# A change to a kernel

A Trainium2 kernel in Tile. Each change is traced through the code before it is run; then its result is given, and at the end why.

## The inputs

From the reference program:

~~~python
D_MODEL = 1024
BATCH = 1
SEQ = 512
DEPTH = 2
N_MIXERS = 2
EXPAND = 2
D_INNER = EXPAND * D_MODEL
HEAD_SIZE = 64
N_HEADS = D_INNER // HEAD_SIZE
LORA_DECAY = 64
LORA_A = 64
LORA_V = 32
N_LERP = 6
CONV_WIDTH = 3
N_RWKV = (DEPTH + 1) // 2
N_CONV = DEPTH // 2
RMS_EPS = 1e-6
GN_EPS = 64e-5
L2_EPS = 1e-12
DEPTH_2 = 1
CHUNK = 64
CONV_DIM = D_MODEL // 2
CONV_WIDTH_2 = 31
N_HEADS_2 = 8
HEAD_DIM = 64
ATT_DIM = N_HEADS_2 * HEAD_DIM
QBLOCK = 128
D_FF = ((8 * D_MODEL + 3 * 256 - 1) // (3 * 256)) * 256
EPS = 1e-6
IN_COLS = 2 * CONV_DIM + 3 * ATT_DIM + 2 * D_MODEL
_drawn_inputs = setup_inputs
def setup_inputs(seed=0):
    out = dict(first_inputs(seed))
    for name, value in second_inputs(seed + 1).items():
        if name != "x":
            out[name + "_2"] = value
    return out
def setup_inputs(seed=0):
    import zlib
    import numpy as np
    out = dict(_drawn_inputs(seed))
    spreads = {}
    factors = {'a_w1': 3.381,
     'a_w2': 3.38,
     'a_lnw': 3.843,
     'a_lnb': 3.817,
     'conv_ln_b_2': 5.103,
     'b_conv_branch_2': 2.964,
     'b_norm': 3.903}
    for name, (base, spread) in spreads.items():
        noise = np.random.default_rng([zlib.crc32(name.encode()), seed]).standard_normal(out[name].shape)
        drawn = base * np.exp(spread * noise) if base else spread * noise
        out[name] = __import__('jax').numpy.asarray(drawn.astype(out[name].dtype))
    for name, factor in factors.items():
        out[name] = (out[name] * factor).astype(out[name].dtype)
    return out
~~~

## The kernel

This version passes the check below. Parts that the changes do not touch are left out, as marked.

~~~python
from contextlib import ExitStack
from functools import partial
import concourse.bass as bass
import concourse.tile as tile
from concourse import mybir
from concourse._compat import with_exitstack
F32 = mybir.dt.float32
F32R = mybir.dt.float32r
I32 = mybir.dt.int32
AF = mybir.ActivationFunctionType
ALU = mybir.AluOpType
AX = mybir.AxisListType
PSUM = bass.MemoryType.PSUM
DRAM = bass.MemoryType.DRAM
P = 128
T = 512
NT = T // P
# ... lines 18 to 21 left out
C = 64
NC = T // C
# ... lines 24 to 30 left out
class Products:
# ... lines 32 to 34 left out
    def bank(self, name="b"):
# ... lines 36 to 49 left out
    def high(self, raw, nk, n, pool):
        hi = pool.tile([P, 1024], F32R, tag="wh", name="wh")
        copy = self.nc.scalar.copy(out=hi[:, :n], in_=raw[:, :n])
# ... lines 53 to 72 left out
    def feat_group(self, ws, x, late=()):
        nc = self.nc
        xh, xl = x
        late = list(late)
# ... lines 77 to 87 left out
    def dense_tok(self, pss, src, x, nk, done, tail=1, ahead=(), prep=None):
# ... lines 89 to 92 left out
        def mm(w, c, k, t):
            wh, wl = w
            kk = 2 * c + k
            s, e = kk == 0, kk == nk - 1
            th, tl = (z[kk][:, t * P:(t + 1) * P] for z in (xh, xl))
            nc.tensor.matmul(pss[t], th, wh[:, k, :], start=s, stop=False)
            nc.tensor.matmul(pss[t], th, wl[:, k, :], start=False, stop=False)
            nc.tensor.matmul(pss[t], tl, wh[:, k, :], start=False, stop=e)
# ... lines 101 to 119 left out
        for f, done in enumerate((first, finish)):
# ... lines 121 to 125 left out
def two_block_kernel(ctx, tc, A, out):
# ... lines 127 to 133 left out
    wraw = ctx.enter_context(tc.tile_pool(name="wraw", bufs=2))
    whl = ctx.enter_context(tc.tile_pool(name="whl", bufs=2))
    small = ctx.enter_context(tc.tile_pool(name="small", bufs=2))
    dram = ctx.enter_context(tc.tile_pool(name="dram", bufs=1, space=DRAM))
    rc = ctx.enter_context(tc.tile_pool(name="rc", bufs=1))
# ... lines 139 to 142 left out
    def split(hi, lo, src):
        copy = nc.scalar.copy(out=hi, in_=src)
# ... lines 145 to 168 left out
    ident = ctile([P, P], "ident")
# ... lines 170 to 211 left out
    with ExitStack() as rk_ctx:
        kept = rk_ctx.enter_context(tc.tile_pool(name="kept", bufs=1))
        first_ctx = rk_ctx.enter_context(ExitStack())
        hid = first_ctx.enter_context(tc.tile_pool(name="hid", bufs=1, side="right"))
# ... lines 216 to 232 left out
        kz = rk_ctx.enter_context(tc.tile_pool(name="kz", bufs=1))
        for name, shape in (("sums", [P, KI // 2, 2, NC, 2]), ("pcl", [P, KI // 2, 2, NC])):
            sconst[name] = kz.tile(shape, F32, tag=name, name=name)
        iv = rk_ctx.enter_context(tc.tile_pool(name="iv", bufs=1))
        shared = dict(xg=[], VU=[])
# ... lines 238 to 241 left out
def pre_phase(nc, tc, A, E):
    pack, col, cols, slot, power, hid = (E[k] for k in ("pack", "col", "cols", "slot", "power", "hid"))
    wraw, whl, small, ident, ones, x_v = (E[k] for k in ("wraw", "whl", "small", "ident", "ones", "x_v"))
# ... lines 245 to 251 left out
    with ExitStack() as s:
        hp = s.enter_context(tc.tile_pool(name="hp", bufs=1))
# ... lines 254 to 298 left out
        def value_out(f, pss):
            def done(t):
                st = hid.tile([P, T], F32, tag="N", name="vst", bufs=2)
# ... lines 302 to 309 left out
        def start():
            wv = value_weights(0)
            F, H, W, X, B, r = {}, {}, {}, {}, {}, {}
# ... lines 313 to 318 left out
            def mm(t, c, passes):
                for k in range(2):
                    for p in passes:
                        a, b = ((0, 0), (1, 0), (0, 1))[p]
                        kk = 2 * c + k
# ... lines 324 to 341 left out
            done = value_out(0, pss)
# ... lines 343 to 399 left out
        class Hidden:
# ... lines 401 to 412 left out
            def end(self):
# ... lines 414 to 478 left out
HEADS = (slice(0, 64), slice(64, 128))
def own(p, c):
    return (c + p) % 2
# ... lines 482 to 484 left out
    def op(self, eng, cost, fn, pri, key, deps=(), use=(), new=(), dma=0.0, mode=None):
        self.append(dict(eng=eng, cost=cost, fn=fn, pri=pri, key=key, deps=deps, use=use, new=new, dma=dma, mode=mode,
                         j=key[0]))
def emit_ops(nc, tc, ops, bufs):
    ET = mybir.EngineType
    order = list_schedule(ops, bufs)
    with tc.manual_schedule(engines={ET.PE, ET.DVE, ET.Activation, ET.Pool, ET.SP}):
        for o in order:
            o["fn"]()
INVERSE = dict(Nq=2, dn=1, X32=1, xtmp=1, Xd=1, X64=2, XT=1, FT=1)
def inverse(nc, E, L, q, pm, deps=()):
    iv, nD, shared = E["iv"], E["nD"], E["shared"]
    rmask, xone = (E["sconst"][k] for k in ("rmask", "xone"))
    S = shared[q] = {}
    op, pri = L.op, 20 if q == 0 else q - 0.5
    def K(*a):
        return (q,) + a
    if "FT" not in shared:
        shared["FT"] = iv.tile([P, 17, 32], F32, tag="FT", name="FT")
        nc.gpsimd.memset(shared["FT"], 0.0)
    FT = shared["FT"]
# ... lines 506 to 510 left out
    def n_diag(h):
        def go():
            N = S["N"].rearrange("p j hd cp c -> p (j hd cp) c")[64 * h + 32:64 * h + 64]
            nc.scalar.copy(out=N[:, :, 0:32], in_=N[:, :, 32:64])
        return go
    def dn(p):
        def go():
            if p == 0:
                S["dn"] = iv.tile([P, 2, 32, 32], F32, tag="dn", name="dn")
            src = S["N"][:, p].rearrange("p hd cp c -> p c (hd cp)")[:, 0:32, :]
            nc.vector.transpose(out=S["dn"][:, p].rearrange("p i (u g) -> p i u g", g=4),
                                in_=src.rearrange("p c (u o) -> p c u o", o=1).to_broadcast([P, 32, 8, 4]))
# ... lines 523 to 525 left out
        nc.scalar.copy(out=S["X32"].rearrange("p j c r -> p j (c r)"),
                       in_=over(xone.rearrange("p c r -> p (c r)"), 2))
# ... lines 528 to 531 left out
        def go():
            if i == 31:
                S["xtmp"] = iv.tile([P, 2, 80], F32, tag="xtmp", name="xtmp")
            w, c = 8 - i // 4, i // 4
            nc.vector.tensor_tensor(out=tmp(i),
                                    in0=S["dn"][:, :, i:i + 1, 0:i].to_broadcast([P, 2, w, i]),
                                    in1=S["X32"][:, :, c:, i:i + 1].to_broadcast([P, 2, w, i]), op=ALU.mult)
        return go
    def x_sub(i):
        def go():
            X = S["X32"][:, :, i // 4:, 0:i]
            nc.vector.tensor_tensor(out=X, in0=X, in1=tmp(i), op=ALU.subtract)
# ... lines 544 to 558 left out
        def go():
            if p == 0:
                S["Xd"] = iv.tile([P, 2, 8, 32], F32, tag="Xd", name="Xd")
            nc.vector.transpose(out=S["Xd"][:, p].rearrange("p u (c g) -> p c u g", g=4),
                                in_=S["X32"][:, p].rearrange("p c (u g) -> p c u g", g=4))
        return go
    def place(b):
        def go():
            if b == 0:
                S["X64"] = iv.tile([P, 16, C], F32, tag="X64", name="X64", bufs=2)
                S["X"] = S["X64"].rearrange("p (j hd cp) c -> p j hd cp c", j=2, hd=2)
            nc.scalar.activation(out=S["X64"][:, :, 32 * b:32 * b + 32],
                                 in_=S["Xd"].rearrange("p j u c -> p (j u) c"), func=AF.Copy,
                                 scale=rmask[:, b:b + 1])
        return go
    def xt():
        S["XT"] = iv.tile([P, 16, 32], F32, tag="XT", name="XT")
        nc.vector.transpose(out=S["XT"], in_=S["X64"][:, :, 0:32])
    def mm16(lhs, rhs, name):
        ps = pm.tile([P, 16, 32], F32, tag="m", name=name)
        for u in range(16):
            for pa in HEADS:
# ... lines 581 to 583 left out
    def ft_mm():
        N = S["N"].rearrange("p j hd cp c -> p (j hd cp) c")
# ... lines 586 to 588 left out
    def h_mm():
        flat = FT.rearrange("p u r -> p (u r)")
        S["ps_h"] = mm16(lambda pa, u: flat[pa, 32 * u:32 * u + 64], S["X64"][:, :, 32:64], "ps_h")
    def h_out(h):
        def go():
            r = slice(64 * h, 64 * h + 32)
            nc.scalar.activation(out=S["X64"][r, :, 32:64], in_=S["ps_h"][r], func=AF.Copy, scale=-1.0)
        return go
    for p in range(2):
        op("DVE", 0.43, xd(p), pri + 0.1, K("xd", p), prev, ["X32"] + (["Xd"] if p else []), [] if p else ["Xd"])
    for b in range(2):
        op("ACT", 0.6, place(b), pri + 0.1, K("place", b), [K("xd", 0), K("xd", 1)],
           ["Xd"] + (["X64"] if b else []), [] if b else ["X64"])
    op("DVE", 0.69, xt, pri + 0.1, K("xt"), [K("place", 0)], ["X64"], ["XT"])
    op("PE", 0.9, ft_mm, pri + 0.1, K("ft_mm"), [K("xt")], ["Nq", "XT"], ["m"], mode="q")
    op("ACT", 0.6, ft, pri + 0.1, K("ft"), [K("ft_mm")], [("m", "ft_mm")], ["FT"])
    op("PE", 0.9, h_mm, pri + 0.1, K("h_mm"), [K("ft"), K("place", 1)], ["FT", "X64"], ["m"], mode="q")
    for h in range(2):
        op("ACT", 0.6, h_out(h), pri + 0.1, K("h_out", h), [K("h_mm")], [("m", "h_mm"), "X64"])
def v_rows(nc, vD, t, j):
# ... lines 609 to 617 stand in the diff
        def go():
            if k == 0:
                xg.append(rc.tile([P, KD, T], F32R, tag="s2", name="xg_hi"))
                xg.append(rc.tile([P, KD, T], F32R, tag="s3", name="xg_lo"))
            nc.sync.dma_start(out=xg[1][:, k, :].bitcast(F32), in_=xgD[:, k, :])
        return go
    def xg_hi(k):
        def go():
            nc.scalar.copy(out=xg[0][:, k, :], in_=xg[1][:, k, :].bitcast(F32))
        return go
    def xg_lo(k):
        def go():
            nc.vector.tensor_tensor(out=xg[1][:, k, :], in0=xg[1][:, k, :].bitcast(F32),
                                    in1=xg[0][:, k, :].bitcast(F32), op=ALU.subtract)
        return go
    for k in range(KD):
        L.op("SP", 0.2, ld_xg(k), pri, (key, "ld_xg", k), deps, dma=1.2)
        L.op("ACT", 0.62, xg_hi(k), pri, (key, "xg_hi", k), [(key, "ld_xg", k)])
        L.op("DVE", 0.69, xg_lo(k), pri, (key, "xg_lo", k), [(key, "xg_hi", k)])
def first_loads(nc, L, E):
    S, kz, iv = E["shared"][0], E["kz"], E["iv"]
    def ld(tag, src, p, bufs):
        def go():
# ... lines 641 to 658 stand in the diff
    gate_input(nc, L, E, 200, [(15, "dense", 7)], 30.5)
def chunk_phase(nc, tc, A, E):
    col, xr, xk, hidw, hida, wraw, whl, hid, kz, kbD, zrD, nD, l2lo = (
        E[k] for k in ("col", "xr", "xk", "hidw", "hida", "wraw", "whl", "hid", "kz", "kbD", "zrD", "nD", "l2lo"))
    gmask = E["sconst"]["gmask"]
    reset, hind, rkind, half, sums, pcl = (E["sconst"][k] for k in ("reset", "hind", "rkind", "half", "sums", "pcl"))
    l2 = E["low_rank"]
    L = Ops()
    op = L.op
    with ExitStack() as s:
# ... lines 669 to 673 left out
        bufs1 = dict(sg=2, dec=2, inv=1, tha=1, kmod=2, kap=1, ksq=1, kap_p=1, rkp=1, rt=2, N=2)
        def st(shape, name):
            return sc.tile(shape, F32, tag=name, name=name, bufs=bufs1[name])
        def chunks(t):
            return t.rearrange("p (c s) -> p c s", s=C)
        def build(j):
# ... lines 680 to 684 left out
            def K(*a):
                return (j,) + a
# ... lines 687 to 690 left out
            for eng, cost, step, pri, key, deps, use, new in (
                    ("SP", 0.3, "load", j - 1.4, K("ld_l2"), [], [], ["l2r"]),
                    ("ACT", 0.31, "high", j - 0.5, K("l2h"), [K("ld_l2")], ["l2r"], ["l2h"]),
                    ("DVE", 0.33, "low", j - 0.5, K("l2l"), [K("l2h")], ["l2r", "l2h"], ["l2l"])):
                op(eng, cost if j else 0.0, partial(l2[step], S, j) if j else (lambda: None), pri, key, deps, use, new,
                   dma=0.7 if j else 0.0)
            def lora(i, x):
                def go():
                    ps = pl.tile([P, T], F32, tag="l", name=f"ps_l{i}")
                    nc.tensor.matmul(ps, S["lh"][:, i, :], x, start=True, stop=False)
                    nc.tensor.matmul(ps, l2lo[:, i, :], x, start=False, stop=True)
                    S[f"l{i}"] = chunks(ps)
                return go
            for i, x in enumerate((hidw, hida)):
                op("PE", 0.46, lora(i, x), j - 0.1 + 0.02 * i, K("lora", i), [K("l2l")], ["l2h", "l2l"], ["l"],
                   mode="w")
# ... lines 707 to 743 left out
                def go():
                    raw = S["raw", which] = wraw.tile([P, 1024], F32, tag="wr", name="wr")
                    nc.sync.dma_start(out=raw.rearrange("p (k f) -> p k f", k=KD),
                                      in_=A["a_w_in"][0, which][:, f0:f0 + P].rearrange("(k p) f -> p k f", p=P))
                return go
            def w_hi(which):
                def go():
                    S["wh", which] = whl.tile([P, 1024], F32R, tag="wh", name="wh")
                    nc.scalar.copy(out=S["wh", which], in_=S["raw", which])
                return go
            def w_lo(which, hf):
                def go():
                    if hf == 0:
                        S["wl", which] = whl.tile([P, 1024], F32R, tag="wl", name="wl")
                    sl = slice(T * hf, T * hf + T)
                    nc.vector.tensor_tensor(out=S["wl", which][:, sl], in0=S["raw", which][:, sl],
                                            in1=S["wh", which][:, sl].bitcast(F32), op=ALU.subtract)
                return go
            def dense(which, x, k):
# ... lines 763 to 771 left out
            for o, which, x in ((0, 1, xk), (1, 0, xr)):
# ... lines 773 to 776 left out
                def go(f):
                    return (lambda: None) if early else f
                op("SP", 0.0 if early else 0.2, go(ld_w(which)), p0 - 1.3, K("ld_w", which), new=["wr"],
                   dma=0.0 if early else 2.5)
# ... lines 781 to 814 left out
                nc.vector.tensor_tensor(out=blocks(S["KB"], mine), in0=pairs(S["kap_p"]), in1=pairs(S["inv"]),
                                        op=ALU.mult)
            op("DVE", 0.69, kb_b, j + 0.55, K("kb_b"), [K("kap_p"), K("inv"), K("kb_k")], ["inv", "kap_p", "KB"])
            def kb_k():
                S["KB"] = kz.tile([P, 1024], F32, tag="KB", name="KB", bufs=2)
                nc.vector.tensor_tensor(out=blocks(S["KB"], other), in0=pairs(S["kmod"]), in1=pairs(S["inv"]),
                                        op=ALU.mult)
            op("DVE", 0.69, kb_k, j + 0.52, K("kb_k"), [K("kmod"), K("inv")], ["kmod", "inv"], ["KB"])
            def zr_z():
                S["ZR"] = kz.tile([P, 1024], F32, tag="ZR", name="ZR", bufs=4)
                nc.vector.tensor_tensor(out=blocks(S["ZR"], mine), in0=pairs(S["kap"]), in1=pairs(S["dec"][:, :, 0:C]),
                                        op=ALU.mult)
            op("DVE", 0.69, zr_z, j + 0.53, K("zr_z"), [K("kap"), K("dec")], ["kap", "dec"], ["ZR"])
            def zr_r():
                nc.vector.tensor_tensor(out=blocks(S["ZR"], other), in0=pairs(rv()), in1=pairs(S["dec"][:, :, 1:]),
                                        op=ALU.mult)
# ... lines 831 to 850 left out
            def n_scale():
                rt = S["rt"].rearrange("p cp (hd o) -> p hd cp o", o=1).to_broadcast([P, 2, NT, C])
                nc.vector.tensor_tensor(out=S["N"], in0=S["N"], in1=rt, op=ALU.mult)
            op("DVE", 0.69, n_scale, j + 1.4, K("n_scale"), [K("n_mask"), K("sums")], ["N", "rt"])
            def store(src, dst):
                def go():
                    t = S[src]
                    nc.sync.dma_start(out=dst[j], in_=t if src != "N" else t.rearrange("p hd cp f -> p (hd cp f)"))
                return go
            op("SP", 0.2, store("KB", kbD), j + 0.9, K("st_kb"), [K("kb_b")], ["KB"], dma=2.5)
            op("SP", 0.2, store("ZR", zrD), j + 1.2, K("st_zr"), [K("zr_r")], ["ZR"], dma=2.5)
            op("SP", 0.2, store("N", nD), j + 1.5, K("st_n"), [K("n_scale")], ["N"], dma=1.3)
            def sums_mm():
                ps = S["ps_s"] = pn.tile([P, 2, NC, 2], F32, tag="s", name="ps_s")
                for c in range(NC):
                    u = own(p, c)
                    nc.tensor.matmul(ps[HEADS[u], 0, c // 2, :], S["ksq"][:, c, :], hind, start=True, stop=True,
                                     skip_group_check=True)
                    nc.tensor.matmul(ps[HEADS[1 - u], 1, c, :], S["rkp"][:, c, :], rkind[:, j, :], start=True,
                                     stop=True, skip_group_check=True)
            op("PE", 1.0, sums_mm, j + 1.31, K("sums_mm"), [K("ksq"), K("rkp")], ["ksq", "rkp"], ["s"], mode="h")
            def sums_out():
                rt = S["rt"] = st([P, NT, 2], "rt")
# ... lines 874 to 876 left out
                for h in range(2):
                    c0 = (h + p) % 2
                    nc.vector.tensor_copy(out=sums[HEADS[h], q, 1, 1 - c0::2, :], in_=S["ps_s"][HEADS[h], 1, 1 - c0::2, :])
                    nc.vector.tensor_copy(out=sums[HEADS[h], q, 0, c0::2, :], in_=rt[HEADS[h]])
            op("DVE", 1.0, sums_out, j + 1.35, K("sums"), [K("sums_mm")], ["s"], ["rt"])
        for j in range(KI):
            build(j)
        inverse(nc, E, L, 0, pm, [(j, "st_n") for j in range(2)])
        first_loads(nc, L, E)
        emit_ops(nc, tc, L, dict(l=2, k=2, s=1, n=1, wr=2, wh=2, wl=2, KB=2, ZR=4, m=1, **bufs1, **INVERSE))
def scan_phase(nc, tc, A, E):
    col, ident, mhalf, vD, xgD, yD, sgD, kbD, zrD, nD, rc, kz, wraw, whl = (
        E[k] for k in ("col", "ident", "mhalf", "vD", "xgD", "yD", "sgD", "kbD", "zrD", "nD", "rc", "kz", "wraw", "whl"))
    gmask, sums, pcl = (E["sconst"][k] for k in ("gmask", "sums", "pcl"))
    L = Ops()
    op = L.op
    Q = KI // 2
    with ExitStack() as s:
        sc = s.enter_context(tc.tile_pool(name="sc2", bufs=1))
        pd = s.enter_context(tc.tile_pool(name="pd", bufs=1, space=PSUM))
        pm = s.enter_context(tc.tile_pool(name="pm", bufs=3, space=PSUM))
        pc = s.enter_context(tc.tile_pool(name="pc", bufs=1, space=PSUM))
        def st(shape, name, bufs=1, dt=F32):
# ... lines 900 to 909 stand in the diff
            S = E["shared"][q]
            def K(*a):
                return (q,) + a
            def G(p):
                g = (2 * q + p) % 4
                return gs[g // 2][:, g % 2 * 2048:g % 2 * 2048 + 2048].rearrange("p (hd c s f) -> p hd c s f", hd=2,
                                                                                c=NC, s=2)
            def ld(tag, src, p, bufs):
                def go():
                    S[tag, p] = kz.tile([P, 1024], F32, tag=tag, name=tag, bufs=bufs)
                    nc.sync.dma_start(out=S[tag, p], in_=src[2 * q + p])
                return go
            def chunked(t):
                return t.rearrange("p (c s f) -> p c s f", c=NC, s=2)
            def ld_v(p):
                def go():
                    S["VU", p] = Vs[(2 * q + p) % 4]
                    v_rows(nc, vD, S["VU", p], 2 * q + p)
                return go
            def ld_vn():
                S["V"] = st([P, NC, 2, C], "V")
                for p in range(2):
                    v_rows(nc, vD, S["V"], 2 * q + p)
            loaded = q == 0
            if loaded:
                for p in range(2):
                    S["VU", p] = Vs[p]
            for p in range(0 if loaded else 2):
# ... lines 938 to 944 stand in the diff
                    ps = [pm.tile([P, 4, 2, C], F32, tag="m", name=f"ps_g{hd}") for hd in range(2)]
                    S["gps", p, b] = ps
                    kb, zr = chunked(S["KB", p]), chunked(S["ZR", p])
                    for c in range(4 * b, 4 * b + 4):
                        for slot in range(2):
                            for hd in range(2):
                                nc.tensor.matmul(ps[hd][HEADS[slot], c % 4, :, :], kb[HEADS[hd], c, slot, :],
                                                 zr[HEADS[hd], c, :, :], start=True, stop=True, skip_group_check=True)
                return go
            def mask(p, b, hd):
                def go():
                    m = gmask[:, 2 * C * p:2 * C * p + 4 * C]
                    nc.vector.tensor_tensor(
                        out=G(p)[:, hd, 4 * b:4 * b + 4, :, :].rearrange("p (a b) s f -> p a (b s f)", b=2),
                        in0=S["gps", p, b][hd].rearrange("p (a b) s f -> p a (b s f)", b=2), in1=over(m, 2),
                        op=ALU.mult)
                return go
            def kbt(p, b):
                def go():
                    ps = S["ps_t", p, b] = pm.tile([P, 4, P], F32, tag="m", name="ps_t")
                    for i in range(4):
                        nc.tensor.transpose(ps[:, i, :], chunked(S["KB", p])[:, 4 * b + i, :, :], ident)
                return go
            def kbt_out(p, b):
                def go():
                    if b == 0:
                        S["KBT", p] = st([P, NC, P], "KBT", 4)
                    nc.scalar.copy(out=S["KBT", p][:, 4 * b:4 * b + 4, :], in_=S["ps_t", p, b])
                return go
            for p in range(2):
                for b in range(2):
                    op("PE", 0.9, gram(p, b), q + 0.01 * (2 * p + b), K("gram", p, b),
                       [], [] if loaded else [("KB", "ld_kb", p), ("ZR", "ld_zr", p)],
                       ["m", "m"] + ([] if b else ["G"]), mode="q")
                    for hd in range(2):
                        op("DVE", 0.69, mask(p, b, hd), q + 0.01 * (2 * p + b), K("mask", p, b, hd),
                           [K("gram", p, b)], [("m", "gram", p, b), ("G", "gram", p, 0)])
            for p in range(2):
                for b in range(2):
                    op("PE", 0.44, kbt(p, b), q + 0.5, K("kbt", p, b), [K("gram", p, 1)], [] if loaded else [("KB", "ld_kb", p)],
                       ["m"] + ([] if b else ["KBT"]), mode="w")
                    op("ACT", 0.59, kbt_out(p, b), q + 0.5, K("KBT", p, b), [K("kbt", p, b)],
                       [("m", "kbt", p, b), ("KBT", "kbt", p, 0)])
            def mm(out, lhs, rhs, start=False):
                nc.tensor.matmul(out, lhs, rhs, start=start, stop=True, skip_group_check=True)
            def each(c):
                for hd in range(2):
                    for p in range(2):
                        yield hd, p, HEADS[own(p, c)], HEADS[1 - own(p, c)]
            def wy(pa, hd, c, y):
                return S["WY"][pa, hd, 2 * (c % 4) + y, :]
            def v_mm(c):
                def go():
# ... lines 998 to 1006 stand in the diff
                    for hd, p, u, v in each(c):
                        i, pa = (1 - own(p, c), v) if y else (own(p, c), u)
                        mm(wy(pa, hd, c, y), chunked(S["ZR", p])[HEADS[hd], c, i, :], S["St", c - 1][HEADS[hd], p, :])
                return go
            def wn(c):
                def go():
                    S["Wn"] = st([P, 2, C], "Wn", 2)
                    nc.scalar.activation(out=S["Wn"], in_=S["WY"][:, :, 2 * (c % 4), :], func=AF.Copy, scale=-1.0)
                return go
            def s_old(c):
# ... lines 1017 to 1046 stand in the diff
                    S["St", c] = st([P, 2, C], "St", 2)
# ... lines 1048 to 1057 stand in the diff
                    if b == 0:
                        S["Y"] = st([P, NC, 2, C], "Y", 2)
                    nc.scalar.copy(out=S["Y"][:, 4 * b:4 * b + 4, :, :].rearrange("p c hd f -> p hd c f"),
                                   in_=S["WY"][:, :, 1::2, :])
                return go
            zs = [] if loaded else [("ZR", "ld_zr", p) for p in range(2)]
            gg = [("G", "gram", p, 0) for p in range(2)]
            kk = [("KBT", "kbt", p, 0) for p in range(2)]
            vv = [] if loaded else [("VU", "ld_v", p) for p in range(2)]
            for c in range(NC):
                e = q - 100 + c / 8
# ... lines 1069 to 1104 stand in the diff
                    if b == 0:
                        S["mu"], S["var"], S["r"] = (st([P, 2, 8], n, 2) for n in ("mu", "var", "r"))
                    mu = S["mu"][:, b, :]
                    nc.vector.tensor_reduce(out=mu, in_=heads_of("Y", b), axis=AX.X, op=ALU.add)
                    nc.vector.tensor_scalar(out=mu, in0=mu, scalar1=-1.0 / 64, scalar2=None, op0=ALU.mult)
                return go
            def heads_of(n, b):
                return S[n][:, 4 * b:4 * b + 4, :, :].rearrange("p c hd f -> p (c hd) f")
            def var(b, u):
                def go():
                    scr = st([P, C], "scr")
                    nc.scalar.activation(out=scr, in_=heads_of("Y", b)[:, u, :], func=AF.Square,
                                         bias=S["mu"][:, b, u:u + 1], accum_out=S["var"][:, b, u:u + 1])
                return go
            def gn(b):
                def go():
                    v, r, mu = (S[n][:, b, :] for n in ("var", "r", "mu"))
                    nc.gpsimd.tensor_scalar(out=v, in0=v, scalar1=1.0 / 64, scalar2=64e-5, op0=ALU.mult, op1=ALU.add)
                    nc.gpsimd.tensor_tensor(out=r, in0=v, in1=mhalf[:, 0:1].to_broadcast([P, 8]), op=ALU.pow)
                    nc.gpsimd.tensor_tensor(out=mu, in0=mu, in1=r, op=ALU.mult)
                return go
            def scale(b, u):
                def go():
                    y = heads_of("Y", b)[:, u, :]
                    nc.scalar.activation(out=y, in_=y, func=AF.Identity, scale=S["r"][:, b, u:u + 1],
                                         bias=S["mu"][:, b, u:u + 1])
                return go
            def bonus(b):
                def go():
                    v = heads_of("V", b)
                    rk = sums[:, q, 1, 4 * b:4 * b + 4, :].rearrange("p c (hd o) -> p (c hd) o", o=1)
                    nc.vector.tensor_tensor(out=v, in0=v, in1=rk.to_broadcast([P, 8, C]), op=ALU.mult)
                return go
            def turn(b):
                def go():
                    for n in "VY":
                        ps = S["t" + n, b] = pm.tile([P, T], F32, tag="m", name="t" + n)
                        for i in range(4):
                            nc.tensor.transpose(ps[:, i * P:(i + 1) * P], S[n][:, 4 * b + i, :, :], ident)
# ... lines 1144 to 1148 left out
            def affine(p, b):
                def go():
                    if (p, b) == (0, 0):
                        S["yo"] = st([P, 2, T], "yo")
                    j = 2 * q + p
                    nc.scalar.activation(out=rows_of(p, b), in_=mine(S["tY", b], p), func=AF.Identity,
                                         scale=col("a_lnw", j), bias=col("a_lnb", j))
                return go
            def total(p, b):
                def go():
                    nc.vector.tensor_tensor(out=rows_of(p, b), in0=mine(S["tV", b], p), in1=rows_of(p, b), op=ALU.add)
                return go
            def y_store(p):
                def go():
                    nc.sync.dma_start(out=yD[(2 * q + p) * P:(2 * q + p + 1) * P, :], in_=S["yo"][:, p, :])
                return go
            e = q + 1.8
            for b in range(2):
# ... lines 1167 to 1175 left out
                op("DVE", 0.69, bonus(b), e, K("bonus", b), [K("ld_vn")], ["V"])
                op("PE", 0.88, turn(b), e, K("turn", b), [K("bonus", b), K("scale", b, 7)], ["V", "Y"], ["m", "m"],
                   mode="w")
                for p in range(2):
# ... lines 1180 to 1182 left out
                    op("DVE", 0.45, total(p, b), e, K("total", p, b), [K("affine", p, b)],
                       [("m", "turn", b), "yo"])
            for p in range(2):
                op("SP", 0.2, y_store(p), e, K("y_store", p), [K("total", p, 0), K("total", p, 1)], ["yo"], dma=1.0)
        xg = E["shared"]["xg"]
        def gate():
            def tile_ops(i):
                S = {}
                def K(*a):
                    return (100 + i,) + a
# ... lines 1193 to 1196 left out
                def w_hi():
                    S["wh"] = whl.tile([P, 1024], F32R, tag="wh", name="wh")
                    nc.scalar.copy(out=S["wh"], in_=S["raw"])
                def w_lo(hf):
                    def go():
                        if hf == 0:
                            S["wl"] = whl.tile([P, 1024], F32R, tag="wl", name="wl")
                        sl = slice(T * hf, T * hf + T)
                        nc.vector.tensor_tensor(out=S["wl"][:, sl], in0=S["raw"][:, sl],
                                                in1=S["wh"][:, sl].bitcast(F32), op=ALU.subtract)
                    return go
                def dense(k):
# ... lines 1209 to 1211 left out
                        wh, wl = (S[n].rearrange("p (k f) -> p k f", k=KD) for n in ("wh", "wl"))
                        nc.tensor.matmul(S["ps"], wh[:, k, :], xg[0][:, k, :], start=k == 0, stop=False)
                        nc.tensor.matmul(S["ps"], wh[:, k, :], xg[1][:, k, :], start=False, stop=False)
                        nc.tensor.matmul(S["ps"], wl[:, k, :], xg[0][:, k, :], start=False, stop=k == KD - 1)
                    return go
                def silu():
                    S["sg"] = st([P, T], "sgt", 2)
                    nc.scalar.activation(out=S["sg"], in_=S["ps"], func=AF.Silu)
                def sg_store():
# ... lines 1221 to 1227 stand in the diff
                    op("DVE", 0.69, w_lo(hf), p0 - 0.25, K("w_lo", hf), [K("w_hi")] + ([K("w_lo", 0)] if hf else []),
                       ["wr", "wh"] + (["wl"] if hf else []), [] if hf else ["wl"])
                for k in range(KD):
                    op("PE", 0.69, dense(k), p0 + k / 16, K("dense", k),
                       [K("w_lo", k // 4)] + ([K("dense", k - 1)] if k else when),
                       ["wh", "wl"] + (["d"] if k else []), [] if k else ["d"], mode="w")
                op("ACT", 0.5, silu, p0 + 0.5, K("silu"), [K("dense", 7)], ["d"], ["sgt"])
                op("SP", 0.2, sg_store, p0 + 0.5, K("sg_store"), [K("silu")], ["sgt"], dma=1.0)
            for i in range(KI):
                tile_ops(i)
# ... lines 1238 to 1244 stand in the diff
LAT = {("PE", "PE"): 0.0, ("POOL", "POOL"): 0.03, ("ACT", "ACT"): 0.0, ("SP", "SP"): 0.2, ("DVE", "DVE"): 0.127,
       ("ACT", "DVE"): 0.15, ("ACT", "PE"): 0.227, ("ACT", "POOL"): 0.16, ("DVE", "ACT"): 0.13, ("DVE", "PE"): 0.202,
       ("DVE", "POOL"): 0.15, ("PE", "ACT"): 0.25, ("PE", "DVE"): 0.2, ("POOL", "ACT"): 0.08, ("POOL", "DVE"): 0.08}
def list_schedule(ops, bufs):
    by_key = {}
    for i, o in enumerate(ops):
        o["i"] = i
        assert o["key"] not in by_key, o["key"]
# ... lines 1253 to 1258 left out
    for o in ops:
        us = []
        for u in o["use"]:
# ... lines 1262 to 1270 left out
            us.append((tag, maker["i"]))
            left[(tag, maker["i"])] = left.get((tag, maker["i"]), 0) + 1
        o["uses"] = us
        o["pre"] = sorted({by_key[d]["i"] for d in o["deps"]} | {m for _, m in us if m != o["i"]})
# ... lines 1275 to 1281 left out
    free = dict(PE=0.0, DVE=0.0, ACT=0.0, POOL=0.0, SP=0.0)
    ready = {e: [(0.0, o) for o in ops if o["eng"] == e and o["n"] == 0] for e in free}
    end, rings, done_use, order, mode, held, pipe = {}, {}, {}, [], None, set(), 0.0
# ... lines 1285 to 1300 left out
    while True:
# ... lines 1302 to 1338 left out
        if e == "PE":
            if o["mode"] != mode:
                cost += SWITCH
            mode = o["mode"]
# ... lines 1343 to 1365 left out
def post_phase(ctx, tc, A, out, E):
    nc = tc.nc
    col, ident, ones, split, slot = (E[k] for k in ("col", "ident", "ones", "split", "slot"))
    wraw, whl, x_v, after, yD, sgD = (E[k] for k in ("wraw", "whl", "x_v", "after", "yD", "sgD"))
# ... lines 1370 to 1373 left out
    small = ctx.enter_context(tc.tile_pool(name="small2", bufs=2))
# ... lines 1375 to 1377 left out
    bank, load_chunk, dense_feat, feat_group, dense_tok, out_proj = (
        M.bank, M.load_chunk, M.dense_feat, M.feat_group, M.dense_tok, M.out_proj)
# ... lines 1380 to 1397 left out
    def sums(name):
# ... lines 1399 to 1483 left out
    with ExitStack() as s:
# ... lines 1485 to 1504 left out
        late = []
# ... lines 1506 to 1508 left out
    with ExitStack() as s:
# ... lines 1510 to 1513 left out
        with tc.tile_pool(name="cq", bufs=1) as cq:
# ... lines 1515 to 1517 left out
            for f in range(KI):
                pu, pc_, pg, pb = group if f == 0 else [dense_feat(bank(), src, hl, KD) for src in z_srcs(f)]
                cu = cus[f % 2]
                us = cq.tile([P, T], F32, tag="us", name="us", bufs=2)
# ... lines 1522 to 1539 left out
        late = []
        ws = out_proj(A["b_w_out"][0], y2, KI, *two_norms(ep, gain, gain2, hl1, late), [src(i) for i in (4, 0, 5, 1)])
        late = [late[i] for i in (2, 4, 0, 1, 3, 5)]
# ... lines 1543 to 1547 left out
    with ExitStack() as s:
        mp = s.enter_context(tc.tile_pool(name="mp", bufs=1))
        conv = mp.tile([P, 4, T], F32, tag="conv", name="conv")
        at = tuple(mp.tile([P, 4, T], F32R, tag=f"at{i}", name=f"at{i}") for i in range(2))
# ... lines 1552 to 1554 left out
        with tc.tile_pool(name="mq", bufs=1) as mq:
# ... lines 1556 to 1631 left out
        with tc.tile_pool(name="mr", bufs=1) as mq:
# ... lines 1633 to 1646 left out
    with ExitStack() as s:
# ... lines 1648 to 1662 left out
        late = []
# ... lines 1664 to 1667 left out
    with ExitStack() as s:
# ... lines 1669 to 1672 left out
        with tc.tile_pool(name="fq", bufs=1) as fq:
# ... lines 1674 to 1693 left out
def attention(nc, tc, E):
    qT, kT, vt, at, mq, bank, filler = (E[k] for k in ("qT", "kT", "vt", "at", "mq", "bank", "filler"))
    tri_neg, ones_neg, cmask, split, table, after = (E[k] for k in ("tri_neg", "ones_neg", "cmask", "split", "table",
                                                                    "after"))
    heads = {}
    def scores(hd):
        hp = slice(64 * (hd % 2), 64 * (hd % 2) + 64)
        i0 = hd // 2
        zs, sps = [None] * NT, [None] * NT
        b13 = bank("z13")
        for i in (0, 1, 3, 2):
# ... lines 1705 to 1707 left out
            mm = nc.tensor.matmul(z, kT[hp, i0, i * P:(i + 1) * P], qT[hp, i0, i * P:], start=i != 3,
# ... lines 1709 to 1724 left out
    def weights(hd):
        hp = slice(64 * (hd % 2), 64 * (hd % 2) + 64)
        i0 = hd // 2
        zs, sps = heads[hd]
# ... lines 1729 to 1748 left out
    for hd in range(NH2):
# ... lines 1750 to 1778 left out
~~~

## The check

Each version is built for the chip and then run in the instruction-level simulator with its race detector on. The run must end, and the outputs must be finite and agree with the reference within bounds. A version can fail by a data race, a semaphore race, a deadlock, NaN or inf, wrong values, a read of memory that it has not written, or a refusal by the build. The simulator fills memory that was never written with NaN and refuses most reads of bytes that still belong to an earlier tile. Tile gives a tile its slot at its first write; tiles of one tag take their slots in the order in which the code first writes them, while other ready work may be reordered; a deadlock over slots is found when the kernel is built. The race detector takes semaphore waits and drains, with what follows from them, as order. Queue order serves between TensorE's matmuls and transposes, except in the row-tile case below; on another engine it does not order a compute instruction's write after an earlier compute instruction's read, whatever the distance. It also counts as data races, when nothing orders them, two engines on one PSUM bank and 32-partition quadrant, reads included; two matmuls from different row tiles of one tiling mode into one bank and quadrant; and two Pool instructions in which different Q7 cores both read or both write the same 16 partitions, the cores being counted from each operand's start partition. A wait on an engine's compute instruction covers its earlier compute instructions. Most reads of SBUF or PSUM bytes last written under another tensor's name are refused, padding included.

## Change 1, to the kernel above

~~~diff
--- before.py
+++ after.py
@@ -609,9 +609,6 @@
     vsrc = vD[:, j * P:(j + 1) * P].rearrange("(cp h s) f -> h s cp f", h=2, s=64)
     for h in range(2):
         nc.sync.dma_start(out=t[HEADS[1 - own(j % 2, h)], h::2, :, :].rearrange("p c hd f -> p c (hd f)"), in_=vsrc[h])
-def clear_own(nc, t, p):
-    for h in range(2):
-        nc.gpsimd.memset(t[HEADS[own(p, h)], h::2, :, :].rearrange("p c hd f -> p c (hd f)"), 0.0)
 def gate_input(nc, L, E, key, deps, pri):
     rc, xgD, xg = E["rc"], E["xgD"], E["shared"]["xg"]
     def ld_xg(k):
@@ -641,18 +638,13 @@
             S[tag, p] = kz.tile([P, 1024], F32, tag=tag, name=tag, bufs=bufs)
             nc.sync.dma_start(out=S[tag, p], in_=src[p])
         return go
-    def clear(p):
+    def ld_v(p):
         def go():
             E["shared"]["VU"].append(iv.tile([P, NC, 2, C], F32, tag=f"VU{p}", name=f"VU{p}"))
-            clear_own(nc, E["shared"]["VU"][p], p)
-        return go
-    def ld_v(p):
-        def go():
             v_rows(nc, E["vD"], E["shared"]["VU"][p], p)
         return go
     for p in range(2):
-        L.op("POOL", 1.1, clear(p), -5, (200, "clear", p))
-        L.op("SP", 0.4, ld_v(p), 30, (200, "ld_v", p), [(200, "clear", p), (12, "dense", 0)], dma=0.7)
+        L.op("SP", 0.4, ld_v(p), 30, (200, "ld_v", p), [(12, "dense", 0)] + ([(200, "ld_v", 0)] if p else []), dma=0.7)
         L.op("SP", 0.2, ld("KB", E["kbD"], p, 2), 31, (200, "ld_kb", p), [(15, "kb_b")], [], ["KB"], dma=2.5)
         L.op("SP", 0.2, ld("ZR", E["zrD"], p, 4), 31, (200, "ld_zr", p), [(15, "zr_z"), (200, "ld_kb", p)], [], ["ZR"],
              dma=2.5)
@@ -900,10 +892,6 @@
             return sc.tile(shape, dt, tag=name, name=name, bufs=bufs)
         gs = [rc.tile([P, KD, T], F32, tag=f"s{b}", name=f"g{b}").rearrange("p k f -> p (k f)") for b in range(2)]
         Vs = E["shared"]["VU"] + [st([P, NC, 2, C], f"VU{b}") for b in (2, 3)]
-        def clear():
-            for p in range(2):
-                clear_own(nc, Vs[2 + p], p)
-        op("POOL", 2.2, clear, -1.0, (0, "clear"))
         def build(q):
             if q:
                 inverse(nc, E, L, q, pm)
@@ -938,7 +926,7 @@
                 op("SP", 0.2, ld("KB", kbD, p, 2), q - 1.4, K("ld_kb", p),
                    [] if q == 0 else [(0, "kbt", p, 1)] if q == 1 else [(q - 1, "ld_kb", p)], [], ["KB"], dma=2.5)
                 op("SP", 0.2, ld("ZR", zrD, p, 4), q - 1.4, K("ld_zr", p), [K("ld_kb", p)] + ([(0, "zs", NC - 1, y) for y in range(2)] if q == 2 else []), [], ["ZR"], dma=2.5)
-                op("SP", 0.4, ld_v(p), q - 1.3, K("ld_v", p), [(0, "clear"), K("ld_zr", p)], [], ["VU"], dma=0.7)
+                op("SP", 0.4, ld_v(p), q - 1.3, K("ld_v", p), [K("ld_zr", p)], [], ["VU"], dma=0.7)
             op("SP", 0.8, ld_vn, q + 1.3, K("ld_vn"), [(q, "u", 0)], [], ["V"], dma=1.4)
             def gram(p, b):
                 def go():
@@ -998,9 +986,7 @@
                     if c % 4 == 0:
                         S["WY"] = pc.tile([P, 2, 8, C], F32, tag="wy", name="wy")
                     for hd, p, u, v in each(c):
-                        mm(wy(u, hd, c, 0), G(p)[:, hd, c, own(p, c), :], S["VU", p][:, c, hd, :], c % 4 == 0)
-                    for hd, p, u, v in each(c):
-                        mm(wy(v, hd, c, 1), G(p)[:, hd, c, 1 - own(p, c), :], S["VU", p][:, c, hd, :])
+                        mm(wy(u, hd, c, 0), G(p)[v, hd, c, own(p, c), :], S["VU", p][v, c, hd, :], c % 4 == 0)
                 return go
             def z_state(c, y):
                 def go():
@@ -1017,30 +1003,27 @@
                 def go():
                     S["us"] = pc.tile([P, 2, 8, C], F32, tag="us", name="us")
                     for p in range(2):
-                        for hd, hp in enumerate(HEADS):
-                            if c:
-                                mm(S["us"][hp, p, 2, :], ident[:, hp], S["St", c - 1][:, p, :], True)
+                        for hp in HEADS:
+                            mm(S["us"][hp, p, 2, :], ident[:, hp], S["St", c - 1][:, p, :], True)
+                return go
+            def u_mm(c):
+                def go():
+                    if c in (0, NC - 1):
+                        S["us"] = pc.tile([P, 2, 8, C], F32, tag="us", name="us")
+                    for hd, p, u, v in each(c):
+                        mm(S["us"][u, 0, hd, :], S["X"][u, p, hd, c // 2, :], S["Wn"][u, hd, :], c in (0, NC - 1) and hd == 0)
+                return go
+            def u_out(c, p):
+                def go():
+                    u = HEADS[own(p, c)]
+                    rn = sums[u, q, 0, c, :].rearrange("p (hd o) -> p hd o", o=1).to_broadcast([64, 2, C])
+                    nc.vector.tensor_tensor(out=S["VU", p][u, c, :, :], in0=S["us"][u, 0, 0:2, :], in1=rn, op=ALU.mult)
+                return go
+            def s_mm(c):
+                def go():
                     for p in range(2):
                         for hd, hp in enumerate(HEADS):
-                            mm(S["us"][hp, p, 2, :], S["KBT", p][:, c, hp], S["VU", p][:, c, hd, :], c == 0)
-                return go
-            def u_mm(c):
-                def go():
-                    if c == NC - 1:
-                        S["us"] = pc.tile([P, 2, 8, C], F32, tag="us", name="us")
-                    for hd, p, u, v in each(c):
-                        mm(S["us"][u, 0, hd, :], S["X"][u, p, hd, c // 2, :], S["Wn"][u, hd, :], c == NC - 1 and hd == 0)
-                return go
-            def u_out(c):
-                def go():
-                    S["U"] = st([P, 2, C], "UU", 2)
-                    rn = sums[:, q, 0, c, :].rearrange("p (hd o) -> p hd o", o=1).to_broadcast([P, 2, C])
-                    nc.vector.tensor_tensor(out=S["U"], in0=S["us"][:, 0, 0:2, :], in1=rn, op=ALU.mult)
-                return go
-            def s_add(c):
-                def go():
-                    for hd, p, u, v in each(c):
-                        mm(S["us"][HEADS[hd], p, 2, :], S["KBT", p][u, c, HEADS[hd]], S["U"][u, hd, :])
+                            mm(S["us"][hp, p, 2, :], S["KBT", p][:, c, hp], S["VU", p][:, c, hd, :], c == 0 and p == 1)
                 return go
             def s_new(c):
                 def go():
@@ -1048,10 +1031,12 @@
                     nc.vector.tensor_tensor(out=S["St", c], in0=S["us"][:, :, 2, :],
                                             in1=pcl[:, q, :, c:c + 1].to_broadcast([P, 2, C]), op=ALU.mult)
                 return go
-            def y_add(c):
-                def go():
-                    for hd, p, u, v in each(c):
-                        mm(wy(v, hd, c, 1), G(p)[u, hd, c, 1 - own(p, c), :], S["U"][u, hd, :])
+            def y_mm(c):
+                def go():
+                    for p in range(2):
+                        for hd in range(2):
+                            v = 1 - own(p, c)
+                            mm(wy(HEADS[v], hd, c, 1), G(p)[:, hd, c, v, :], S["VU", p][:, c, hd, :])
                 return go
             def y_out(b):
                 def go():
@@ -1069,36 +1054,37 @@
                 b = c // 4
                 w = [("wy", "v_mm", 4 * b)]
                 last, end = c == NC - 1, c % 4 == 3
-                opens = ("us", "u", c) if last else ("us", "s_old", c)
-                late = c in (0, 1, 2, 4, 5)
-                op("PE", 0.5, v_mm(c), e if c % 4 == 0 else e - 0.115, K("v_mm", c),
+                keep = 0 < c < NC - 1
+                opens = ("us", "s_old", c) if keep else ("us", "u", c)
+                op("PE", 0.23, v_mm(c), e - (0.115 if c % 4 else 0.0), K("v_mm", c),
                    [K("mask", p, b, hd) for p in range(2) for hd in range(2)] + ([K("y_out", 0)] if c == 4 else []) +
-                   ([K("u", c - 1)] + ([K("y_add", c - 2)] if c % 4 > 1 else []) if c % 4 else []),
-                   gg + vv + (w if c % 4 else []), [] if c % 4 else ["wy"], mode="h")
+                   ([K("u", c - 1)] if c % 4 else []),
+                   gg + vv + (w if c % 4 else []), [] if c % 4 else ["wy"], mode="q")
+                st_ = [("St", "s_new", c - 1)]
+                if keep:
+                    op("PE", 0.25, s_old(c), e + 0.005 * (c != 4), K("s_old", c),
+                       [K("s_new", 3), K("v_mm", 4)] if c == 4 else [K("zs", c, 1)], st_, ["us"], mode="h")
                 if c:
                     for y in range(2):
-                        op("PE", 0.15, z_state(c, y), e, K("zs", c, y), [K("zs", c, 0)] if y else [K("v_mm", c), K("s_new", c - 1)],
-                           zs + [("St", "s_new", c - 1)] + w, mode="q")
+                        op("PE", 0.15, z_state(c, y), e, K("zs", c, y), [K("zs", c, 0)] if y else
+                           [K("v_mm", c), K("s_new", c - 1)] + ([K("s_old", 4)] if c == 4 else []), zs + st_ + w, mode="q")
                 op("ACT", 0.3, wn(c), e, K("wn", c), [K("zs", c, 1) if c else K("v_mm", 0)], w, ["Wn"])
+                op("PE", 0.26, u_mm(c), e, K("u", c),
+                   [K("wn", c)] + ([K("s_old", c)] if keep else []) +
+                   ([] if c or not q else [K("h_out", 0), K("h_out", 1), K("place", 0)]),
+                   ([] if q == 0 else ["X64"]) + [("Wn", "wn", c)] + ([opens] if keep else []), [] if keep else ["us"],
+                   mode="q")
+                done = [K("u_out", c, p) for p in range(2)]
+                for p in range(2):
+                    op("DVE", 0.23, u_out(c, p), e, K("u_out", c, p), [K("u", c)], [opens] + vv)
                 if not last:
-                    op("PE", 0.5 if c else 0.27, s_old(c), e + 0.005, K("s_old", c),
-                       [K("zs", c, 1)] if c else [K("KBT", p, b) for p in range(2) for b in range(2)],
-                       kk + vv + ([("St", "s_new", c - 1)] if c else []), ["us"], mode="h")
-                op("PE", 0.26, u_mm(c), e, K("u", c),
-                   [K("wn", c)] + ([] if last else [K("s_old", c)]) +
-                   ([] if c or not q else [K("h_out", 0), K("h_out", 1), K("place", 0)]),
-                   ([] if q == 0 else ["X64"]) + [("Wn", "wn", c)] + ([] if last else [opens]), ["us"] if last else [],
-                   mode="q")
-                op("DVE", 0.3, u_out(c), e, K("u_out", c), [K("u", c)], [opens], ["UU"])
-                op("PE", 0.25, y_add(c), e + 0.007, K("y_add", c), [K("u_out", c)] + ([K("u", c + 1)] if late else []),
-                   gg + w + [("UU", "u_out", c)], mode="q")
-                if not last:
-                    op("PE", 0.15, s_add(c), e + 0.009, K("s_add", c),
-                       [K("u_out", c)] + ([K("v_mm", c + 1)] if (c + 1) % 4 else []) + ([] if late else [K("y_add", c)]),
-                       kk + [opens, ("UU", "u_out", c)], mode="q")
-                    op("DVE", 0.3, s_new(c), e, K("s_new", c), [K("s_add", c)], [opens], ["St"])
+                    op("PE", 0.27, s_mm(c), e, K("s_mm", c), done + ([K("v_mm", c + 1)] if (c + 1) % 4 else []) +
+                       ([] if c else [K("KBT", p, b) for p in range(2) for b in range(2)]), kk + vv + [opens], mode="h")
+                    op("DVE", 0.3, s_new(c), e, K("s_new", c), [K("s_mm", c)], [opens], ["St"])
+                op("PE", 0.27, y_mm(c), e + 0.006, K("y_mm", c), done + ([] if last else [K("s_mm", c)]),
+                   gg + vv + w, mode="h")
                 if end:
-                    op("ACT", 0.6, y_out(b), e + 0.04, K("y_out", b), [K("y_add", i) for i in range(4 * b, c + 1)],
+                    op("ACT", 0.6, y_out(b), e + 0.04, K("y_out", b), [K("y_mm", i) for i in range(4 * b, c + 1)],
                        w + (["Y"] if b else []), [] if b else ["Y"])
             def mean(b):
                 def go():
@@ -1221,7 +1207,7 @@
                     nc.sync.dma_start(out=sgD[i * P:(i + 1) * P, :], in_=S["sg"])
                 p0 = 1.2 + i / 2
                 at = max(0.0, (i - 1) * Q / (KI - 1))
-                when = [(int(at), "u_out", int((at % 1) * 8))] if i else []
+                when = [(int(at), "u_out", int((at % 1) * 8), 1)] if i else []
                 op("SP", 0.2, ld_w, p0 - 1.0, K("ld_w"), [], [], ["wr"], dma=2.5)
                 op("ACT", 1.04, w_hi, p0 - 0.3, K("w_hi"), [K("ld_w")], ["wr"], ["wh"])
                 for hf in range(2):
@@ -1238,7 +1224,7 @@
         for q in range(Q):
             build(q)
         gate()
-        emit_ops(nc, tc, L, dict(KB=2, ZR=4, V=1, VU=4, m=3, G=4, KBT=4, wy=1, UU=2, **INVERSE,
+        emit_ops(nc, tc, L, dict(KB=2, ZR=4, V=1, VU=4, m=3, G=4, KBT=4, wy=1, **INVERSE,
                                  Wn=2, us=1, St=2, Y=2, mu=2, yo=1, wr=2, wh=2, wl=2, d=1, sgt=2))
 SWITCH = 0.2
 GRACE = dict(PE=0.45, DVE=0.2, ACT=0.2, POOL=99.0, SP=99.0)
~~~

### Trace

1. The hunks in order.
   - `clear_own` is deleted.
   - `first_loads`: `clear(p)` and its POOL op go. `ld_v(p)` now makes `VU{p}`, and p=1 depends on p=0.
   - `scan_phase`: the memset of `Vs[2]`, `Vs[3]` and its dep in `ld_v` go.
   - `v_mm` contracts 64 rows `v` and writes only the y=0 columns of `wy`.
   - `s_old` keeps only the identity product. `u_mm` opens `us` at c=0 and 7. `u_out(c, p)` writes into `VU`. `s_mm` replaces `s_add`, and `y_mm` replaces `y_add`. Tag `UU` disappears.
   - The ops table, the gate's `when` key and the `bufs` dict follow.

2. Is an unwritten half of VU now read? `v_rows` writes `HEADS[1 - own(j % 2, h)], h::2`. With p=0, even chunks get rows 64-127 and odd chunks rows 0-63. `v_mm` reads `S["VU", p][v, c, hd, :]` with v = `HEADS[1 - own(p, c)]`, the loaded rows. `s_mm` and `y_mm` read all 128 rows of chunk c. Rows `u` of that chunk come from `u_out(c, p)`, and both ops carry `done`, the keys for p=0 and p=1. So VU0 to VU3 need no memset.

3. Does `VU` get appended in order? `ld_v(0)` appends VU0, and p=1 has `[(200, "ld_v", 0)] if p`, so index p is valid. `Vs` then picks up both.

4. Algebra. Earlier, G over all rows times VU with zero U rows gave the V part, and `y_add` added G[u]·U. Now `y_mm` uses `G(p)[:, hd, c, v, :]` with VU holding both, which is the same sum. `s_mm` uses KBT over all rows, the earlier `s_old` product plus `s_add`. `u_out` shapes: in0 `us[u, 0, 0:2, :]` is [64,2,64], `rn` is broadcast to [64,2,64], out `VU[u, c, :, :]` is [64,2,64]. There is one PSUM and one SBUF input, which VectorE may take. The two p values cover both halves.

5. Written-bits in `us`, [P,2,8,64] fp32 = 4096 bytes, two banks.
   - c=0: `u_mm` starts at hd=0 for p=0 (half 0) and p=1 (half 1), clearing bank 0 on all quadrants; hd=1 overwrites. `s_mm` for p=0 writes slot 2 of bank 0 without start, where the bits are clear, so it overwrites. For p=1 it starts in each half of bank 1.
   - c=3: `s_old` starts in both halves of both banks, `u_mm` (dep `s_old`) overwrites columns 0-127 of bank 0, and `s_mm` adds on slot 2.
   - c=7: `u_mm` starts as at c=0, and there is no `s_mm`.
   The Trainium skill's page on PSUM gives this rule: first_mm clears the bank on the written quadrants, and other matmuls overwrite where the bit is clear. The bits fit.

6. Written-bits in `wy`, one bank per hd. `v_mm` at c=0 and c=4 starts on four distinct (bank, half) pairs, and none clears another's data. At c=0 the y=1 column is first written by `y_mm`, with a clear bit: overwrite. At c=5, `zs(5,1)` overwrites and `y_mm(5)` adds. No start follows inside the group of four chunks.

7. Row tiles: is there a new conflict? `v_mm` now takes row tile v into half u, while `z_state(c, 0)` takes row tile `HEADS[hd]` into the same half of bank hd. For c=1, hd=0, p=0: own=1, so v is rows 0-63, equal to HEADS[0]; p=1 has v = rows 64-127, which differs. So a pair of different row tiles of 64×64 mode shares a bank and quadrant. The Trainium skill's page on PSUM says software must synchronise these.
   For c=1: `s_mm(0)` has dep `v_mm(1)`, `s_new(0)` waits for `s_mm(0)`, and `zs(1)` reads `St` from `s_new(0)`. That wait covers `v_mm(1)`. The same holds for c=2, 3, 5, 6, 7.

8. For c=4, `s_mm(3)` does not depend on `v_mm(4)`. Here the order is `v_mm(4)`, then `s_old(4)` (dep `K("v_mm", 4)`), then `zs(4)` (dep `K("s_old", 4)`). `s_old` contracts `ident[:, hp]` over 128 partitions, so it occupies both row tiles, in another mode. Queue order links `v_mm(4)` to it and it to `zs(4)`, since neither pair is between row tiles of one mode. This path rests on the detector chaining those two links, which is a small residual risk.

9. The reverse direction: `zs(c-1)` against `v_mm(c)`. `v_mm(c)` depends on `u(c-1)`, which waits for `wn(c-1)` on ScalarE, which is issued after `zs(c-1, 1)` and reads the same banks. That is closed. `v_mm` against `v_mm` of another chunk always pairs half u with the other row half. `u_mm` pairs half u with row tile u. `y_mm`, `s_mm` and `s_old` use all rows.

10. Op cycles. `v_mm(c+1)` needs `u(c)`, `s_mm(c)` needs `v_mm(c+1)` and `u_out`, and `y_mm(c)` needs `s_mm(c)`. `y_out(0)` needs `y_mm(0..3)`, and `v_mm(4)` needs `y_out(0)`; `s_mm(3)` has no `v_mm(4)` dep because 4 % 4 is 0. `us` has one slot: all users (`u`, `u_out`, `s_mm`, `s_new`) list `opens`, so `s_old(c+1)` comes after `s_new(c)`. No cycle appears. The gate key gains `1`; at i=15, at=7.47 gives chunk 3 of q=7, which exists.

11. Reuse of VU. `Vs[(2q+p) % 4]`: q=2 overwrites what q=0 used. For q=0 `vv` is empty, so the count `VU=4` does not guard it. `ld_v(2, p)` depends on `ld_zr(2, p)`, which depends on `(0, "zs", 7, y)`. Before, q=0's last VU read preceded that. Now `u_out(0,7,p)` and `y_mm(0,7)` touch VU after `zs(7)`. Does the load come first in emitted order? No dep forbids it. By the costs, after `zs`: `wn` ends about 0.55, `u` about 1.04, the two `u_out` about 1.7, and `y_mm` starts near 1.9. `ld_zr` alone costs 0.2 plus 2.5 of DMA before `ld_v` may start, near 2.7 or later. The chain has priority near -99, so it leads each queue, though one long non-chain op (`w_hi`, 1.04) may delay it. The scheduler's inner lines are left out. On these costs `y_mm(0,7)` is emitted first, and Tile then orders the DMA after it. For q=3 onward, `vv` is in `u_out` and `y_mm`, so the count guards reuse.

12. Space: tag `UU` (2 × 512 bytes) goes and no tile is added. PSUM stays at 1+3+2+2 = 8 banks.

13. Weighing: no certain fault was met. The riskiest new access is `y_mm(0,7)` reading VU with `ld_v(2, p)` ordered only by modelled time, closed by `K("ld_zr", p)` with its 2.5 DMA; a failure there would show as wrong values. Next is `v_mm(4)` against `zs(4)`, closed by the `K("s_old", 4)` dep. The forecast is that the version passes.

Verdict before the run: it passes the check (chance of passing: 72 in 100).

### Result

The version failed with a data race.

~~~text
PsumBankConflict: PSUM bank conflict (core 0): PE WRITE(wy_4280) and the earlier PE WRITE(wy_4280) both use PSUM bank 4, partitions 0-31, and nothing orders them: the earlier instruction is PE instruction #2098 and engine PE is only synchronized with PE instructions through #2094. PSUM collision: two Tensor Engine matmuls from different row tiles (stationary operands at SBUF partitions 64 and 0, tiling mode 64x64) write the same PSUM bank quadrant (partitions 0-63 and 0-63) without ordering. The PE array runs different row tiles of one tiling mode concurrently; on trn2 this is NRT error 1004 (PSUM_COLLISION) at 4 or more fp32 columns per matmul and silently wrong sums at 1-2 columns.
Prior Instruction I-4281 :  PE Matmult wait:S[Activation_49]>=298 out=[dt.float32@wy_4280_set:[[1024, 64], [1, 64]]] in=[dt.float32@VU0_3162_set+66048:[[1024, 64], [1, 64]], dt.float32@g0_3905_set+262656:[[4096, 64], [1, 64]]] start_tensor_calc=True stop_tensor_calc=True tile_size=(64, 64) tile_position=(64, 0) 
Current Instruction I-4292 :  PE Matmult out=[dt.float32@wy_4280_set:[[1024, 64], [1, 64]]] in=[dt.float32@St_4269_set:[[128, 64], [1, 64]], dt.float32@ZR_3882_set+512:[[1024, 64], [1, 64]]] start_tensor_calc=False stop_tensor_calc=True tile_size=(64, 64) tile_position=(0, 0) 
~~~

## Trying a fix

Step 8 named this pair: I-4281 is `v_mm(4)`, rows 64-127 (offsets 66048, 262656), and I-4292 is `zs(4, 0)`, rows 0-63. Intervening `s_old(4)` gives only queue order; synchronization stops at #2094, before #2098. `s_new(3)` must wait beyond `v_mm(4)`, as for other chunks.

~~~diff
--- before.py
+++ after.py
@@ -1079,8 +1079,8 @@
                     op("DVE", 0.23, u_out(c, p), e, K("u_out", c, p), [K("u", c)], [opens] + vv)
                 if not last:
-                    op("PE", 0.27, s_mm(c), e, K("s_mm", c), done + ([K("v_mm", c + 1)] if (c + 1) % 4 else []) +
+                    op("PE", 0.27, s_mm(c), e, K("s_mm", c), done + [K("v_mm", c + 1)] +
                        ([] if c else [K("KBT", p, b) for p in range(2) for b in range(2)]), kk + vv + [opens], mode="h")
                     op("DVE", 0.3, s_new(c), e, K("s_new", c), [K("s_mm", c)], [opens], ["St"])
-                op("PE", 0.27, y_mm(c), e + 0.006, K("y_mm", c), done + ([] if last else [K("s_mm", c)]),
+                op("PE", 0.27, y_mm(c), e + 0.006, K("y_mm", c), done + ([] if end else [K("s_mm", c)]),
                    gg + vv + w, mode="h")
                 if end:
~~~

The order becomes `y_mm(3)`, `y_out(0)`, `v_mm(4)`, `s_mm(3)`, `s_new(3)`, `zs(4)`. The wait of `s_new(3)` on `s_mm(3)` covers `v_mm(4)`, and the `St` wait carries that back to TensorE. Dropping `s_mm(3)` from the deps of `y_mm(3)` avoids a cycle, and no tile or count changes. The remaining risk is that the moved schedule exposes another fault, such as `ld_v(2, p)` against `y_mm(0, 7)`, which only modelled time separates. Chance of passing: 80 in 100.

The patched version passed the check.

The run confirms that the patched order passes, and the check found no second fault behind the first; the patched version was not run on a chip. The patch cures the fault, since `s_new(3)` now waits on a TensorE op issued after `v_mm(4)`. It gives up the freedom to run `s_mm(3)` and `s_new(3)` before or beside `y_mm(3)` and `y_out(0)`. The older edges through `s_old(4)` stay and were not tested apart.

## Why change 1 failed

The check's rule decides: queue order does not serve across row tiles of one tiling mode that write one PSUM bank and quadrant, so the outer pair needs a semaphore wait or a drain. Before the change, `v_mm` contracted all 128 rows, which is no row tile of the 64x64 mode.

The Trainium skill's PSUM page says that two TensorE writes from different row tiles of one tiling mode into one bank and quadrant raise error 1004 at four or more fp32 columns per matmul; these write 64. No version was run on a chip, so whether the full-row `s_old(4)` between them would prevent the overlap there is not shown.

The trace in hindsight. Step 8 went wrong, though it found the exact place. It wrote "Queue order links `v_mm(4)` to it and it to `zs(4)`, since neither pair is between row tiles of one mode", and assumed that two queue-order links chain into an order for the outer pair. `K("v_mm", 4)` and `K("s_old", 4)` are both edges between PE ops. In the failing version no printed op on another engine had to come after `v_mm(4)` and before `zs(4, 0)`, so those edges brought no wait.

Step 13 repeated the mistake when it called this pair "closed by the `K("s_old", 4)` dep", and it ranked the VU reuse of step 11 above it. Step 11's concern is `ld_v(2, p)` against `y_mm(0, 7)`. The patched version keeps those accesses and their deps and passed, so no run shows a fault there.

The closures of steps 7 and 9 for the other chunks hold. The patched version brings `v_mm(4)` under the closure of step 7.

To carry over. When a change narrows a matmul's contraction to one row tile, pair it with every matmul, earlier or later, from a different row tile of the same tiling mode into the same PSUM bank and quadrant. For each pair find a semaphore wait or a drain that puts the second after the first, such as a wait through another engine. An intervening full-row matmul on TensorE does not count as that order in this check.
